# A change to a kernel

A Trainium2 kernel in raw Bass. Each change is traced through the code before it is run; then its result is given, and at the end why.

## The inputs

From the reference program:

~~~python
D_MODEL = 1024
BATCH = 1
SEQ = 256
DEPTH = 1
HEAD_DIM = 64
SWA_HEADS = 8
SWA_KV_HEADS = 2
SWA_WINDOW = 128
SWA_BLOCK = 128
RNN_WIDTH = D_MODEL
RNN_BLOCKS = 16
RNN_BLOCK_WIDTH = RNN_WIDTH // RNN_BLOCKS
RNN_CONV = 4
RGLRU_C = 8.0
MOBA_HEADS = 8
MOBA_BLOCK = 256
MOBA_TOPK = 3
NUM_BUCKETS = 32
MAX_DISTANCE = 2048
D_FF = 2816
FFN_CONV = 3
RMS_EPS = 1e-6
NEG_INF = -1e30
N_BRANCH = 3
SWA_Q = SWA_HEADS * HEAD_DIM
SWA_KV = SWA_KV_HEADS * HEAD_DIM
MOBA_W = MOBA_HEADS * HEAD_DIM
IN_WIDTHS = (SWA_Q, SWA_KV, SWA_KV, RNN_WIDTH, RNN_WIDTH, MOBA_W, MOBA_W, MOBA_W, N_BRANCH * D_MODEL)
IN_OFFSETS = tuple(sum(IN_WIDTHS[:i + 1]) for i in range(len(IN_WIDTHS) - 1))
D_IN = sum(IN_WIDTHS)
D_MIX = SWA_Q + RNN_WIDTH + MOBA_W
DEPTH_2 = 2
CTX_LEN = 256
GRID_W = 64
N_MIXERS = 3
DA_HEADS = 8
DA_HEAD_DIM = 64
DA_V_DIM = 2 * DA_HEAD_DIM
ROPE_F = DA_HEAD_DIM // 4
ROPE_THETA = 10000.0
Q_BLOCK = 128
FN_GROUPS = 8
FN_GROUP_DIM = D_MODEL // FN_GROUPS
HY_ORDER = 2
def setup_inputs(seed=0):
    out = dict(first_inputs(seed))
    for name, value in second_inputs(seed + 1).items():
        if name != "x":
            out[name + "_2"] = value
    return out
def setup_inputs(seed=0):
    import zlib
    import numpy as np
    out = dict(_drawn_inputs(seed))
    spreads = {}
    factors = {'norm_mix': 4.92,
     'norm_ffn': 2.797,
     'qnorm_a': 8.0,
     'knorm_a': 8.0,
     'sinks': 8.0,
     'rnn_conv_b': 7.89,
     'rnn_gate_a_b': 8.0,
     'rnn_gate_x_b': 8.0,
     'qnorm_c': 8.0,
     'knorm_c': 8.0,
     'ffn_conv_b': 5.825,
     'norm1_g_2': 8.0,
     'norm2_g_2': 3.003,
     'attn_lq1_2': 7.038,
     'attn_lk1_2': 8.0,
     'attn_subln_g_2': 6.664,
     'fnet_b_o_2': 4.639,
     'final_g_2': 2.834}
    for name, (base, spread) in spreads.items():
        noise = np.random.default_rng([zlib.crc32(name.encode()), seed]).standard_normal(out[name].shape)
        drawn = base * np.exp(spread * noise) if base else spread * noise
        out[name] = __import__('jax').numpy.asarray(drawn.astype(out[name].dtype))
    for name, factor in factors.items():
        out[name] = (out[name] * factor).astype(out[name].dtype)
    return out
~~~

## The kernel

This version passes the check below. Parts that the changes do not touch are left out, as marked.

~~~python
import math
from contextlib import ExitStack
import numpy as np
import concourse.bass as bass
from concourse import mybir
from concourse.alu_op_type import AluOpType as ALU
F = mybir.dt.float32
R = mybir.dt.float32r
I32 = mybir.dt.int32
ACT = mybir.ActivationFunctionType
AX = mybir.AxisListType.X
D = 1024
# ... lines 13 to 16 left out
FF1 = 2816
FF2 = 3584
NEXP = 8
# ... lines 20 to 26 stand in the diff
C_OHA, C_OHC, C_TRI, C_IOTA, C_EIDX, C_ONE = 2432, 2816, 3200, 3328, 3456, 3464
C_END = 3592
def t5_bucket(d):
# ... lines 30 to 85 left out
    def do(self, fn, *toks):
        self.wait(*toks)
        self.n += 1
        fn(self.eng).then_inc(self.sem, 1)
        return (self.sem, self.n)
# ... lines 91 to 97 left out
class Slots:
    pump = None
    def __init__(self, bufs):
        self.bufs, self.free, self.order = bufs, [[] for _ in bufs], list(range(len(bufs)))
    def busy(self):
        return not self.order
    def get(self):
        while self.busy() and Slots.pump():
            pass
        assert self.order, "every slot is in use"
        k = self.order.pop(0)
        return k, self.bufs[k], self.free[k]
    def put(self, k, *toks):
        assert k not in self.order
        self.free[k] = list(toks)
        self.order.append(k)
def build(nc, a, out, dbg=None):
    ctx = ExitStack()
    dbg = dbg or {}
    def sb(name, shape, dt=F, c=ctx):
        return c.enter_context(nc.sbuf_tensor(name, shape, dt))
    def sem(name):
        return ctx.enter_context(nc.semaphore(name))
    with ctx:
# ... lines 122 to 128 left out
        X = sb("X", [128, 8, S])
        cst = sb("cst", [128, 384])
        one = sb("one", [128, 128])
        vt = [sb(f"vt{i}", [128, 128]) for i in range(4)]
# ... lines 133 to 140 left out
        PG = PT = Slots(banks)
        MA = Slots(macc)
        SQ = Slots(sqb)
        RS = Slots(rst)
        s_raw = [sem(f"s_raw{i}") for i in range(NR + NX)]
        ident, bones, JJ = cst[:, C_ID:C_ID + 128], cst[:, C_BO:C_BO + 128], cst[:, C_J:C_J + 128]
        dma_sems = {}
        def load(name, pairs, *toks, q=pool):
            s = dma_sems.setdefault(name, [None, 0])
            if s[0] is None:
                s[0] = sem("d_" + name)
            q.wait(*toks)
            for o, i in pairs:
                s[1] += 16
                q.eng.dma_start(o, i).then_inc(s[0], 16)
            return (s[0], s[1])
        plan = []
# ... lines 158 to 164 left out
        def mslabs(w, g, which):
            return [("M", (which, g, k0), w[k0 * 512:(k0 + 1) * 512, g * 512:(g + 1) * 512]
                     .rearrange("(k p) n -> p k n", p=128), 4, 512) for k0 in range(2)]
        def mix(gs, ms):
            o, j = [], 0
            for i, g in enumerate(gs):
                o.append(g)
                while j < len(ms) and j < (i + 1) * len(ms) / len(gs):
                    o.append(ms[j])
                    j += 1
            return o + ms[j:]
# ... lines 176 to 179 left out
        z_cols = [0, 256, 512, 2816, 3072, 3328, 3584, 3840, 4096]
        for j in range(4):
            z_cols += [768 + 256 * j, 1792 + 256 * j]
        gcols = lambda cs: [4352 + 1024 * g + 256 * c for c in cs for g in range(3)]
        zs = lambda cols: [s for c in cols for s in gslabs(win, 8, c, ("z", c))]
        m0 = [s for g in range(4, 12) for s in mslabs(wmod, g, 0)]
        m1 = [s for g in range(12) for s in mslabs(ada[0], g, 1)]
# ... lines 187 to 207 stand in the diff
            r = []
            for tag, w in (("w1", a["moe_w1_2"][0, e]), ("w3", a["moe_w3_2"][0, e])):
                for k0 in range(2):
# ... lines 211 to 218 left out
        for i, (e, n) in enumerate(steps):
            plan += eslabs(e, n)
            if i:
                plan += dslabs(*steps[i - 1])
        plan += dslabs(*steps[-1])
        if "cut" in dbg:
            plan = plan[:dbg["cut"](plan)]
        where, used, wide, nxt, raw_free = [], {}, [None], [0], {}
        def place(i):
            while len(where) <= i:
# ... lines 229 to 236 left out
        def raw_view(i):
            _, _, src, nk, nc_ = plan[i]
            return raw[place(i)[0]][:, :nk * nc_].rearrange("p (k n) -> p k n", k=nk)
        def issue():
            while nxt[0] < len(plan):
                i = nxt[0]
                s, _, p = place(i)
# ... lines 244 to 246 left out
                sp.eng.dma_start(raw_view(i), plan[i][2]).then_inc(s_raw[s], 16)
                nxt[0] += 1
        def arrived(i):
# ... lines 250 to 256 stand in the diff
        lows, moe = [], [False]
        def flush_lows():
            while lows:
                lows.pop(0)()
        def prepare(i):
            kind, tag, src, nk, w = plan[i]
            if kind == "G":
                k = gcount[0] % NP
                gcount[0] += 1
                assert pair_free[k] is not None
                n = nk * w
                r, h, l = raw[place(i)[0]][:, :n], whi[k][:, :n], wlo[k][:, :n]
                th = act.do(lambda e: e.copy(h, r), arrived(i), pair_free[k])
                pf, pair_free[k] = pair_free[k], None
                pair_of[i] = k
                def low():
                    tl = dve.do(lambda e: e.tensor_tensor(l, r, h.bitcast(F), ALU.subtract), arrived(i), th, pf)
                    pair_tok[i] = raw_free[i] = [th, tl]
                    issue()
                lows.append(low)
                if moe[0]:
                    flush_lows()
                return
            else:
                which, g, k0 = tag
                v = raw_view(i)
                cs = [(which, {0: 0, 1: 8, 3: 8}[which])]
                if which == 1 and g < 4:
                    cs.append((2, 16))
                toks = []
                for dest, c0 in cs:
                    if k0 == 0:
                        kk, acc, fr = MA.get()
                        mstate[dest, g] = [kk, acc, fr]
                    kk, acc, t = mstate[dest, g]
                    for j in range(4):
                        sc = csil[:, c0 + k0 * 4 + j:c0 + k0 * 4 + j + 1]
                        if k0 == 0 and j == 0:
                            t = dve.do(lambda e, sc=sc, acc=acc: e.tensor_scalar(acc[:, :], v[:, 0, :], sc, None, ALU.mult),
                                       arrived(i), t, csil_tok)
                        else:
                            t = dve.do(lambda e, sc=sc, acc=acc, j=j: e.scalar_tensor_tensor(
                                out=acc[:, :], in0=v[:, j, :], scalar=sc, in1=acc[:, :], op0=ALU.mult, op1=ALU.add),
                                arrived(i), t)
                    mstate[dest, g][2] = t
                    toks.append(t)
                raw_free[i] = toks
            issue()
        mod_tok = {}
        def reduce_mod(i):
            which, g, k0 = plan[i][1]
            if k0 == 0:
                return
            for dest in [which] + ([2] if which == 1 and g < 4 else []):
                kk, acc, t = mstate.pop((dest, g))
                b, bank, fr = PT.get()
                for j in range(4):
                    f = lambda e, j=j, acc=acc, bank=bank: e.matmul(bank[:, j:j + 1], acc[:, j * 128:(j + 1) * 128],
                                                                    one[:, 0:1], start=True, stop=True)
                    if j < 3:
                        pe.run(f, t, fr, t_c)
                    else:
                        tp = pe.do(f)
                MA.put(kk, tp)
                bias = {0: vec("b_mod"), 1: vec("ada_b0"), 2: vec("ada_b0"), 3: vec("ada_b1")}[dest]
                td = dve.do(lambda e, g=g, bank=bank, dest=dest: e.tensor_tensor(
                    modT[dest][:, 4 * g:4 * g + 4], bank[:, 0:4], bias[:, 4 * g:4 * g + 4], ALU.add), tp, vec_tok)
                PT.put(b, td)
                mod_tok[dest, g] = td
        def advance(n):
# ... lines 327 to 335 stand in the diff
            skip_mods()
            i = pos[0]
            assert plan[i][1] == tag, (plan[i][1], tag)
            advance(i + 1)
# ... lines 340 to 345 stand in the diff
            l = wlo[k][:, :nk * w].rearrange("p (k n) -> p k n", k=nk)
            pos[0] += 1
# ... lines 348 to 354 stand in the diff
        running = [False]
        def pump():
            if running[0] or not (live or pending or urgent):
# ... lines 358 to 360 left out
        Slots.pump = pump
        def tick():
            flush_lows()
# ... lines 364 to 372 left out
        def step():
            while pending and len(live) < LIMIT[0]:
                live.append(pending.pop(0))
            for _ in range(min(RATE[0], len(live))):
# ... lines 377 to 382 left out
                while pending and len(live) < LIMIT[0]:
                    live.append(pending.pop(0))
        def drain():
            while live or pending or urgent:
                tick()
        def now(g):
            for _ in g:
# ... lines 390 to 397 left out
        def step_wait(xt, kk):
            if isinstance(xt, Chunks):
                while xt[kk] is None:
                    tick()
                pe.wait(xt[kk])
        def gemmT(tags_kts, xh, xl, xt, evac, two=None, keep=False):
            k_all = sum(k for _, k in tags_kts)
# ... lines 405 to 416 left out
            for n_, (tag, _) in enumerate(tags_kts):
# ... lines 418 to 451 left out
        vlist = [[("norm_mix", a["norm_mix"], 8), ("norm_ffn", a["norm_ffn"], 8), ("b_mod", a["b_mod"], 48),
# ... lines 453 to 459 left out
                 [("fcw2", a["ffn_conv_w"][:, 2:3, :], 44), ("fcb", a["ffn_conv_b"], 44), ("sub", a["attn_subln_g_2"], 1),
                  ("qa", a["qnorm_a"], 0), ("ka", a["knorm_a"], 0), ("qc", a["qnorm_c"], 0), ("kc", a["knorm_c"], 0)]]
        with ExitStack() as c0:
            vn = [sb(f"vn{i}", [128, 128], F, c0) for i in range(4)]
# ... lines 464 to 466 left out
            bias_dram = nc.dram_tensor("bias_rows", (16, 384), F, kind="Internal")
            crow = sb("crow", [24, 128], F, c0)
            t_cr = load("crow", [(crow[8 * n:8 * n + 8, :], ap) for n, ap in enumerate((
                a["c"].rearrange("o (n p) -> (o n) p", p=128), a["c_2"].rearrange("o (n p) -> (o n) p", p=128),
                a["c_ctx_2"].rearrange("(n p) -> n p", p=128)))], q=sp)
            t_c = load("cst", [(cst[:, :], a["consts"][:, 0:384]), (one[:, :], a["consts"][:, C_ONE:C_ONE + 128])], q=act)
# ... lines 473 to 479 stand in the diff
                for name, ap, n in vl:
                    vrows[name] = (ti, r0, max(n, 1))
                    if n == 0:
                        for hh_ in range(2):
                            pairs.append((vn[ti][r0:r0 + 1, hh_ * 64:hh_ * 64 + 64], ap))
# ... lines 485 to 487 left out
                    while len(flat.shape) > 2:
                        flat = flat.rearrange("a b c -> a (b c)")
# ... lines 490 to 501 stand in the diff
            def vec(name):
                ti, r0, n = vrows[name]
                return vt[ti][:, r0:r0 + n]
            x_tok = []
            def transpose_in(src, t_src, dst, toks=()):
                r = Chunks()
                for c in range(0, 8, 2):
                    b, bank, fr = PT.get()
                    for m in range(2):
                        for tb_ in range(2):
                            t = pe.do(lambda e, m=m, tb_=tb_, c=c, bank=bank: e.transpose(
                                bank[:, m * 256 + tb_ * 128:m * 256 + tb_ * 128 + 128],
                                src[:, tb_, (c + m) * 128:(c + m + 1) * 128], ident), fr, t_src, t_c)
                    tt = act.do(lambda e, c=c, bank=bank: e.copy(
# ... lines 516 to 519 left out
            class Stats:
# ... lines 521 to 523 left out
                def flush(self, last=False):
                    k, sq, t = self.q.pop(0)
                    for m in range(2):
                        st, sp_ = self.n == 0 and m == 0, last and m == 1
                        t = pe.do(lambda e, m=m, st=st, sp_=sp_, sq=sq: e.matmul(self.bank[:, 0:S], one[:, :], sq[:, m * S:(m + 1) * S],
                                                                          start=st, stop=sp_), t, self.fr, t_c)
# ... lines 530 to 544 left out
                def close(self, width):
                    while self.late:
                        tick()
                    while self.q:
# ... lines 549 to 552 left out
                    return k, r, act.do(lambda e: e.activation(r[:, 0:S], r[:, 0:S], ACT.Exp, scale=-0.5), t)
            xst = Stats()
            for r in transpose_in(xn, t_x, X):
# ... lines 556 to 569 stand in the diff
                       fr, t_r, t_r1)
            t2 = pe.do(lambda e: e.matmul(bank2[0:16, 0:384], rnat[0:33, :], oh[0:33, 384:768], start=True, stop=True), fr2)
            rows2 = sb("rrow2", [16, 384], F, c0)
            ta = act.do(lambda e: e.activation(rows[:, :], bank[0:16, 0:384], ACT.Copy, scale=8.0), t1)
# ... lines 574 to 576 left out
            t_bias = load("brow", [(bias_dram[0:8, :], rows[0:8, :]), (bias_dram[8:16, :], rows2[8:16, :])], ta, tb)
            init_fence = fence() + [t_bias]
        def split(dst_h, dst_l, src, toks, wfree=None):
            th = act.do(lambda e: e.copy(dst_h, src), toks, wfree)
            return [th, dve.do(lambda e: e.tensor_tensor(dst_l, src, dst_h.bitcast(F), ALU.subtract), toks, wfree, th)]
        def coeff(col, g, scale, mt):
            o = nA[:, col:col + 8]
            return o, dve.do(lambda e: e.scalar_tensor_tensor(out=o, in0=scale, scalar=1.0, in1=g, op0=ALU.add, op1=ALU.mult), mt, vec_tok)
        def modulate(x, rs, xtoks, A, At, shift, st, hh, hl, wfree):
# ... lines 586 to 595 left out
            for c in range(0, 8, 2):
                kt, tt, ft = SQ.get()
                t2s = []
                for m in range(2):
                    t1 = dve.do(lambda e, c=c, tt=tt, m=m: e.scalar_tensor_tensor(
                        out=tt[:, m * S:(m + 1) * S], in0=x[:, c + m, :], scalar=A[:, c + m:c + m + 1],
                        in1=r_, op0=ALU.mult, op1=ALU.mult), tr, At, ft, xtoks)
                    t2s.append(act.do(lambda e, c=c, tt=tt, m=m: e.activation(
                        hh[:, c + m, :], tt[:, m * S:(m + 1) * S], ACT.Identity, bias=shift[:, c + m:c + m + 1]), t1, st, wfree))
# ... lines 605 to 608 left out
            RS.put(k, t1)
            return toks
        c1 = ctx.enter_context(ExitStack())
        HH, HL = sb("HH", [128, 8, S], R, c1), sb("HL", [128, 8, S], R, c1)
# ... lines 613 to 615 left out
        o_tok = [[] for _ in range(16)]
        c2 = ctx.enter_context(ExitStack())
        KA, KC = sb("KA", [128, 2, S], F, c2), sb("KC", [128, 4, S], F, c2)
        VA, VC = sb("VA", [128, 2, 128], F, c2), sb("VC", [128, 2, 512], F, c2)
        BI = Slots([sb(f"bi{i}", [128, S], F, c2) for i in range(4)])
        SS = Slots([sb(f"ss{i}", [128, 384], F, c2) for i in range(3)])
        PTB = Slots([sb(f"ptb{i}", [128, 384], F, c2) for i in range(3)])
        st8 = Slots([sb(f"st{i}", [128, 16], F, c2) for i in range(4)])
        snk = sb("snk", [128, 16], F, c2)
        GW = Slots([sb(f"gw{i}", [128, 2, 2, 128], F, c2) for i in range(2)])
        clam = sb("clam", [128, 48], F, c2)
        RT = Slots([[sb(f"rt{i}_{n}", [128, 2, S], F, c2) for n in range(5)] for i in range(2)])
        t_snk = load("snk", [(snk[:, 0:8], a["sinks"].broadcast_to([128, 8]))], init_fence)
# ... lines 629 to 631 left out
        def load_gates(j):
# ... lines 633 to 635 left out
            return k, gw, load(f"gw{k}", prs, t_m, fr)
        L = vec("lam")
        cl = lambda i: clam[:, 8 * i:8 * i + 8]
        t = dve.do(lambda e: e.tensor_scalar(cl(1), L, -1.0, None, ALU.mult), vec_tok, init_fence)
# ... lines 640 to 654 left out
        A0, At0 = coeff(0, vec("norm_mix"), modT[0][:, 8:16], mod_tok[0, 3])
        h_tok = modulate(X, xrs, x_tok, A0, At0, modT[0][:, 0:8], mod_tok[0, 1], HH, HL, init_fence)
        z_ready = {}
        def norm_pair(bank, b, tok, dst, gains, n=512):
            while SQ.busy() or RS.busy():
# ... lines 660 to 663 left out
            while PT.busy() or RS.busy():
# ... lines 665 to 673 left out
            td = dve.do(lambda e: e.scalar_tensor_tensor(out=dst, in0=bank[:, 0:n], scalar=gains,
                                                         in1=r[:, 0:n], op0=ALU.mult, op1=ALU.mult), t, vec_tok, init_fence)
# ... lines 676 to 678 left out
        def norm_heads(dst, gains, key):
            def ev(bank, tok, b):
                def rest():
                    z_ready.setdefault(key, []).append((yield from norm_pair(bank, b, tok, dst, gains)))
# ... lines 683 to 688 left out
        b, bank, fr = PG.get()
# ... lines 690 to 731 left out
        def attention(h, q, k, v, toks, och, swa):
# ... lines 733 to 749 left out
            for qb, (o0, nk) in enumerate(spans):
                t1 = dve.do(lambda e: e.tensor_reduce(st[:, qb:qb + 1], bank[:, o0:o0 + nk], AX, ALU.max), t, fq, init_fence)
            if swa:
                t1 = dve.do(lambda e: e.tensor_scalar(st[:, 2:4], st[:, 0:2], -0.125, snk[:, 8 + h:9 + h], ALU.mult, ALU.min), t1, t_snk)
            else:
                t1 = dve.do(lambda e: e.tensor_scalar(st[:, 2:4], st[:, 0:2], -0.125, None, ALU.mult), t1)
# ... lines 756 to 915 left out
        c2 = ctx.enter_context(ExitStack())
# ... lines 917 to 931 left out
        for c in range(4):
# ... lines 933 to 960 left out
            t1 = tt2(gs[0], gs[0], gs[1], ALU.add, tts)
            t1 = tt2(gs[0], gs[0], gs[2], ALU.add, t1)
            t1 = split(HH[:, 2 * c:2 * c + 2, :], HL[:, 2 * c:2 * c + 2, :], gs[0], t1, hfree)
            mtok += [t1, t1]
# ... lines 965 to 979 left out
        r, mk, xst = residual(modT[0][:, 16:24], mod_tok[0, 5])
# ... lines 981 to 983 left out
        if dbg.get("stop") == "mix":
# ... lines 985 to 990 left out
        HH, HL = sb("HH2", [128, 8, S], R, c1), sb("HL2", [128, 8, S], R, c1)
        c2 = ctx.enter_context(ExitStack())
        FH, FL = sb("FH", [128, 22, S], R, c2), sb("FL", [128, 22, S], R, c2)
        A1, At1 = coeff(8, vec("norm_ffn"), modT[0][:, 32:40], mod_tok[0, 9])
        h_tok = modulate(X, xrs, x_tok, A1, At1, modT[0][:, 24:32], mod_tok[0, 7], HH, HL, hfree)
        UC = Slots([sb(f"uc{i}", [128, 2, S], F, c2) for i in range(3)])
        cw = lambda k, c: (vec("fcw01")[:, 44 * k + c:44 * k + c + 1] if k < 2 else vec("fcw2")[:, c:c + 1])
        f_tok = Chunks([None] * 22)
        def conv_ev(which, c):
            def ev(bank, tok, b):
                k_, u, fu = UC.get()
                for m in range(2):
                    ch = 22 * which + 2 * c + m
                    t = act.do(lambda e: e.activation(u[:, m, :], bank[:, m * S:(m + 1) * S], ACT.Identity,
                                                      bias=vec("fcb")[:, ch:ch + 1], scale=cw(2, ch)), tok, fu, hfree)
# ... lines 1006 to 1028 left out
        def split_later(toks, c, hh, hl, src, t, wf):
            hi, lo = hh[:, 2 * c:2 * c + 2, :], hl[:, 2 * c:2 * c + 2, :]
            th = act.do(lambda e: e.copy(hi, src), t, wf)
            yield
            tl = dve.do(lambda e: e.tensor_tensor(lo, src, hi.bitcast(F), ALU.subtract), t, wf, th)
            toks[2 * c] = toks[2 * c + 1] = [th, tl]
        c3 = ctx.enter_context(ExitStack())
        cn, cT = sb("cn", [128, 1, 1024], F, c3), sb("cT", [128, 8, S], F, c3)
        def context():
            ct = Chunks([[] for _ in range(8)])
            wf = hfree
            for tb_ in range(2):
                t_x = load("cn", [(cn[:, 0, :], a["ctx_2"][0, tb_ * 128:(tb_ + 1) * 128, :])], wf)
                yield
                yield
                for c in range(0, 8, 4):
                    while PT.busy():
                        yield
                    b, bank, fr = PT.get()
                    for j in range(4):
                        t = pe.do(lambda e: e.transpose(bank[:, j * 128:(j + 1) * 128], cn[:, 0, (c + j) * 128:(c + j + 1) * 128], ident), fr, t_x)
                    wf = t
                    t = act.do(lambda e: e.copy(cT[:, c:c + 4, tb_ * 128:tb_ * 128 + 128], bank[:, :].rearrange("p (j t) -> p j t", j=4)), t, hfree)
# ... lines 1052 to 1055 left out
            while PT.busy():
                yield
            st_ = Stats()
            for c in range(0, 8, 2):
                while SQ.busy():
                    yield
                st_.add(cT[:, c:c + 2, :], ct[c])
# ... lines 1063 to 1068 stand in the diff
            while len(SQ.order) < 3:
                yield
            ctx_tok.extend(modulate(cT, rs, ct, Ac, Act_, modT[2][:, 0:8], mod_tok[2, 1], HHc, HLc, hfree))
# ... lines 1072 to 1077 left out
        r, mk, xst = residual(modT[0][:, 40:48], mod_tok[0, 11])
# ... lines 1079 to 1087 left out
        c2 = ctx.enter_context(ExitStack())
        Ax, Axt = coeff(24, vec("n10"), modT[1][:, 8:16], mod_tok[1, 3])
        h_tok = modulate(X, xrs, x_tok, Ax, Axt, modT[1][:, 0:8], mod_tok[1, 1], HH, HL, hfree)
# ... lines 1091 to 1095 left out
        t_cs = load("cs", [(cs[:, 0:512], a["consts"][:, C_COS:C_COS + 512]), (rot, a["consts"][:, C_ROT:C_ROT + 128])], cfree)
        z_ready = {}
        def rope(c, dst, tz, key):
            while PT.busy() or SQ.busy():
# ... lines 1100 to 1106 left out
            for m in range(2):
                t1 = tt2(z[:, m * S:(m + 1) * S], bank[:, m * S:(m + 1) * S], cs[:, 256:512], ALU.mult, t, t_cs, fz)
            PT.put(b, t1)
            for m in range(2):
                t2 = tt2(dst[:, m, :], dst[:, m, :], cs[:, 0:256], ALU.mult, t, t_cs)
            t3 = tt2(dst, dst, zz, ALU.add, t1, t2)
            SQ.put(k, t3)
            z_ready[key, c] = t3
        def q_ev(c):
            def ev(bank, tok):
                tz = act.do(lambda e: e.copy(Q2[:, 2 * c:2 * c + 2, :], bank[:, :].rearrange("p (m t) -> p m t", m=2)), tok, cfree)
# ... lines 1118 to 1120 left out
        def k_ev(c):
            def ev(bks, tok):
                tz = [act.do(lambda e: e.copy(K2[:, 2 * c + m, :], bks[m][:, :]), tok, cfree) for m in range(2)]
# ... lines 1124 to 1128 left out
        t_l = load("lq", [(lq[:, n, :], a[nm].broadcast_to([128, 64])) for n, nm in
# ... lines 1130 to 1134 left out
        t = act.do(lambda e: e.activation(lt[:, 2:4], lt[:, 0:2], ACT.Exp), t)
        t_lm = dve.do(lambda e: e.scalar_tensor_tensor(out=lt[:, 4:5], in0=lt[:, 2:3], scalar=lam_init, in1=lt[:, 3:4],
                                                       op0=ALU.add, op1=ALU.subtract), t)
# ... lines 1138 to 1151 stand in the diff
                    yield
                kp, pp, fp = PP.get()
                ks, s, fs = ST.get()
                bks = []
                for n in range(2):
                    r0 = 64 * n
                    b, bank, fr = PT.get()
                    t = pe.do(lambda e: e.matmul(bank[:, :], Q2[r0:r0 + 64, h, qb * 128:qb * 128 + 128],
                                                 K2[r0:r0 + 64, h, :], start=True, stop=True), fr, tq)
                    bks.append((b, bank))
                yield
# ... lines 1163 to 1169 stand in the diff
                    PT.put(b, te)
                yield
                t = dve.do(lambda e: e.reciprocal(s[:, 6:8], s[:, 4:6]), te)
                t = tt2(s[:, 8:9], s[:, 7:8], LAM, ALU.mult, t, t_lm)
                t = dve.do(lambda e: e.tensor_scalar(pp[:, 1, :], pp[:, 1, :], s[:, 8:9], None, ALU.mult), t)
                t = dve.do(lambda e: e.scalar_tensor_tensor(out=pp[:, 0, :], in0=pp[:, 0, :], scalar=s[:, 6:7], in1=pp[:, 1, :],
# ... lines 1176 to 1188 stand in the diff
            yield
            while PT.busy():
                yield
            b, bank, fr = PT.get()
            for j in range(4):
                tp = pe.do(lambda e: e.matmul(bank[:, 0:S], V2[:, j, h * 128:(h + 1) * 128], at[:, j, :], start=(j == 0), stop=(j == 3)),
                           fr, t, z_ready["v", h // 2])
            AT.put(ka, tp)
            while SQ.busy():
# ... lines 1198 to 1201 left out
            to = act.do(lambda e: e.copy(Q2[:, h, :], bank[:, 0:S]), tp)
            PT.put(b, to)
            yield
            while PT.busy() or RS.busy():
# ... lines 1206 to 1217 left out
        for c in range(4):
# ... lines 1219 to 1226 left out
            z_ready["v", c] = []
            for n in range(2):
                tt = act.do(lambda e: e.copy(V2[:, 2 * n:2 * n + 2, 256 * c:256 * c + 256],
                                             bb[n][1][:, :].rearrange("p (b n) -> p b n", b=2)), (t, t2)[n], cfree)
                PG.put(bb[n][0], tt)
                z_ready["v", c].append(tt)
# ... lines 1233 to 1241 left out
        r, mk, xst = residual(modT[1][:, 16:24], mod_tok[1, 5])
# ... lines 1243 to 1250 left out
        c2 = ctx.enter_context(ExitStack())
        HH, HL = sb("HH4", [128, 8, S], R, c2), sb("HL4", [128, 8, S], R, c2)
        FH, FL = sb("FH4", [128, 28, S], R, c2), sb("FL4", [128, 28, S], R, c2)
        UC = Slots([sb(f"ud{i}", [128, 2, S], F, c2) for i in range(2)])
        A1, At1 = coeff(32, vec("n20"), modT[1][:, 32:40], mod_tok[1, 9])
        h_tok = modulate(X, xrs, x_tok, A1, At1, modT[1][:, 24:32], mod_tok[1, 7], HH, HL, hfree)
# ... lines 1257 to 1279 left out
        r, mk, xst = residual(modT[1][:, 40:48], mod_tok[1, 11])
# ... lines 1281 to 1288 left out
        c2 = ctx.enter_context(ExitStack())
        FX = sb("FX", [128, 8, S], F, c2)
        FN = sb("FN", [128, 2, 8, 256], F, c2)
        HH, HL = sb("HH5", [128, 8, S], R, c2), sb("HL5", [128, 8, S], R, c2)
        fcs = sb("fcs", [128, 1280], F, c2)
        t_f = load("fcs", [(fcs[:, :], a["consts"][:, C_FD:C_FD + 1280])], hfree)
        A1, At1 = coeff(40, vec("n11"), modT[3][:, 8:16], mod_tok[3, 3])
        def norm_full(dst, rs, A, At, shift, st, toks, wf):
            k, r, t = rs
            o = Chunks()
            for c in range(8):
                t1 = dve.do(lambda e, c=c: e.scalar_tensor_tensor(out=dst[:, c, :], in0=X[:, c, :], scalar=A[:, c:c + 1],
                                                                  in1=r[:, 0:S], op0=ALU.mult, op1=ALU.mult), t, toks, At, wf)
                if shift is not None:
                    t1 = act.do(lambda e, c=c: e.activation(dst[:, c, :], dst[:, c, :], ACT.Identity, bias=shift[:, c:c + 1]), t1, st)
# ... lines 1304 to 1341 left out
        c2 = ctx.enter_context(ExitStack())
# ... lines 1343 to 1346 left out
        RK = sb("RK", [128, 2, 8], F, c2)
        CN = sb("CN", [128, 64], F, c2)
# ... lines 1349 to 1414 left out
        b, bank, fr = PT.get()
# ... lines 1416 to 1423 left out
        for j in range(3):
            sj = CN[:, 24 + 8 * j:32 + 8 * j]
            t1 = dve.do(lambda e: e.tensor_scalar(sj, CN[:, 16:24], float(j + 1), None, ALU.is_equal), t)
            t1 = tt2(sj, sj, CN[:, 8:16], ALU.mult, t1)
            t1 = dve.do(lambda e: e.tensor_tensor_reduce(CN[:, 56:64], sj, eix, 1.0, 0.0, ALU.mult, ALU.add, CN[:, 49 + j:50 + j]), t1, t_ov)
            t1 = dve.do(lambda e: e.tensor_scalar(CN[:, 49 + j:50 + j], CN[:, 49 + j:50 + j], -1.0, 8.0, ALU.mult, ALU.add), t1)
            t1 = dve.do(lambda e: e.tensor_scalar(CN[:, 49 + j:50 + j], CN[:, 49 + j:50 + j], 7.0, None, ALU.min), t1)
            for tb_ in range(2):
                t1 = dve.do(lambda e: e.tensor_tensor_reduce(CN[:, 56:64], sj, RK[:, tb_, :], 1.0, -float(CAP), ALU.mult, ALU.add,
                                                             OV[:, tb_, j:j + 1]), t1, tr, hfree)
                t1 = dve.do(lambda e: e.tensor_tensor_reduce(CN[:, 56:64], sj, ro(tb_, 7), 1.0, 0.0, ALU.mult, ALU.add,
# ... lines 1435 to 1454 left out
        PG, PT = Slots(banks[0:4]), Slots(banks[4:6])
        PG.free, PT.free = fb[0:4], fb[4:6]
        def gather(cols, rk, off, gate, m0):
# ... lines 1458 to 1469 left out
            for c in range(8):
# ... lines 1471 to 1477 left out
                t1 = act.do(lambda e, c=c, bank=bank: e.copy(xh[:, c, :], bank[:, 0:256]), t, fx, mfree)
# ... lines 1479 to 1498 left out
        def up(G, n_in, tags):
# ... lines 1500 to 1518 left out
            t1 = act.do(lambda e: e.activation(hb[:, :], res[0][1][:, :], ACT.Silu), res[0][2], fh, mfree)
            PG.put(res[0][0], t1)
            t2 = tt2(hb[:, :], res[1][1][:, :], hb[:, :], ALU.mult, t1, res[1][2])
            PG.put(res[1][0], t2)
            return kh, hb, t2
        def turn(kh, hb, th):
            b, bank, fr = PT.get()
            for j in range(4):
                t = pe.do(lambda e, j=j, bank=bank: e.transpose(bank[:, j * 128:(j + 1) * 128], hb[:, j * 128:(j + 1) * 128], ident), fr, th)
# ... lines 1528 to 1552 left out
        def collect(G, n_in, t):
            gs = G["gsl"][:, n_in:n_in + 1]
            tl = []
            for half in range(2):
                sl = slice(half * 512, half * 512 + 512)
                th = act.do(lambda e, half=half, sl=sl: e.activation(YH[:, sl], YB[half][:, :], ACT.Copy, scale=gs), t, G["tg"], state["ys"], mfree)
                tl.append(dve.do(lambda e, half=half, sl=sl: e.scalar_tensor_tensor(
                    out=YL[:, sl], in0=YB[half][:, :], scalar=gs, in1=YH[:, sl].bitcast(F), op0=ALU.mult, op1=ALU.subtract), th, state["ys"], mfree))
            state["yfree"] = tl
            return tl + [th]
# ... lines 1563 to 1578 left out
        def run_experts(order, gathers, extra=False):
# ... lines 1580 to 1584 left out
            for (e, n) in order:
                G = gathers[e // 2]
# ... lines 1587 to 1601 left out
            (pe_, pn), _ = prev
# ... lines 1603 to 1606 left out
        def release(late, t, gathers):
            G, n_in, _, e = late
# ... lines 1609 to 1616 left out
        flush_lows()
# ... lines 1618 to 1621 left out
        main = (pe, act, dve)
        n_over = nc.values_load(CI[0:1, 0:1], min_val=0, max_val=3)
        pe, act, dve = (Queue(q.eng, sem("s_over_" + n)) for q, n in zip(main, ("pe", "act", "dve")))
# ... lines 1625 to 1631 stand in the diff
            ring.free = [[] for _ in ring.bufs]
        state = {"yfree": [], "ys": [], "mo": []}
        ovt = lambda n, tb_, j, o: OV[:, tb_, o + j:o + j + 1] if n == 0 else OV[:, tb_, 3:4]
        for j in range(3):
            with nc.If(n_over > j):
                ex = nc.sync.value_load(CI[0:1, 1 + j:2 + j], min_val=0, max_val=7)
                eu = [a[f"moe_w{w}_2"] for w in (1, 3)]
                for n in range(8):
                    if n < 7:
                        for tag, w in (("w1", eu[0]), ("w3", eu[1])):
                            for k0 in range(2):
                                src = w[0, bass.ds(ex, 1), k0 * 512:(k0 + 1) * 512, n * 512:(n + 1) * 512]
                                plan.append(("G", (tag, 0, n, k0), src.rearrange("a (k p) n -> p (a k) n", p=128), 4, 512))
                    if n:
                        for k0 in range(2):
                            r0 = (n - 1) * 512 + k0 * 256
                            src = a["moe_w2_2"][0, bass.ds(ex, 1), r0:r0 + 256, :]
                            plan.append(("G", ("w2", 0, n - 1, k0), src.rearrange("a (k p) n -> p (a k) n", p=128), 2, 1024))
                issue()
                G = gather(None, lambda n, tb_: ovt(n, tb_, j, 0), 0, lambda n, tb_: ovt(n, tb_, j, 4), None)
# ... lines 1652 to 1660 left out
        for ring in (PG, PT, SQ, RS):
            ring.free = [[] for _ in ring.bufs]
        xst, tx = Stats(), []
        for c in range(8):
            tx.append(dve.do(lambda e, c=c: e.scalar_tensor_tensor(out=X[:, c, :], in0=MO[:, c, :], scalar=modT[3][:, 40 + c:41 + c],
                                                                   in1=X[:, c, :], op0=ALU.mult, op1=ALU.add), dve.now(), mod_tok[3, 11]))
# ... lines 1667 to 1669 left out
        fin = norm_full(X, xrs, vec("fing"), vec_tok, None, None, tx, None)
# ... lines 1671 to 1673 left out
def finish(v):
    nc, pe, act, dve, pool, sp = (v[k] for k in ("nc", "pe", "act", "dve", "pool", "sp"))
    PT, X, ident, load, fence, out = (v[k] for k in ("PT", "X", "ident", "load", "fence", "out"))
# ... lines 1677 to 1679 left out
    with c:
        toks = []
        for tb in range(2):
            for c4 in range(0, 8, 4):
                b, bank, fr = PT.get()
                for j in range(4):
                    t = pe.do(lambda e, j=j, c4=c4, tb=tb, bank=bank: e.transpose(
                        bank[:, j * 128:(j + 1) * 128], X[:, c4 + j, tb * 128:tb * 128 + 128], ident), fr, v["x_tok"])
# ... lines 1688 to 1690 left out
        t_out = load("out", [(out[0, tb * 128:(tb + 1) * 128, :], o[:, tb, :]) for tb in range(2)], toks, q=sp)
# ... lines 1692 to 1698 left out
def kernel(**inputs):
# ... lines 1700 to 1703 left out
    for name in _USED:
        v = np.ascontiguousarray(inputs[name])
        arrays[f"in_{name}"] = v
        aps[name] = nc.dram_tensor(f"in_{name}", v.shape, mybir.dt.from_np(v.dtype), kind="ExternalInput").ap()
    v = constants()
    arrays["in_consts"] = v
    aps["consts"] = nc.dram_tensor("in_consts", v.shape, F, kind="ExternalInput").ap()
    out = nc.dram_tensor("out_0", (1, S, D), F, kind="ExternalOutput").ap()
# ... lines 1712 to 1714 left out
~~~

## The check

Each version is built for the chip and then run in the instruction-level simulator with its race detector on. The run must end, and the outputs must be finite and agree with the reference within bounds. A version can fail by a data race, a semaphore race, a deadlock, NaN or inf, wrong values, a read of memory that it has not written, or a refusal by the build. The simulator fills memory that was never written with NaN and refuses most reads of bytes that still belong to an earlier tile.

## Change 1, to the kernel above

~~~diff
--- before.py
+++ after.py
@@ -20,7 +20,7 @@
 NR = 4
 NX = 1
 NP = 3
-LOOK = 2
+LOOK = 3
 CAP = 128
 C_ID, C_BO, C_J, C_ROT = 0, 128, 256, 512
 C_COS, C_SIN, C_FD, C_FL = 640, 896, 1152, 1408
@@ -187,21 +187,21 @@
         m3 = [s for g in range(12) for s in mslabs(ada[1], g, 3)]
         for g in (0, 1, 2, 3):
             plan += mslabs(wmod, g, 0)
-        plan += mix(zs(z_cols[:9]), m0[:6])
-        plan += zs(z_cols[9:] + gcols((0, 1)))
+        plan += mix(zs(z_cols[:9]), m0[:8])
+        plan += mix(zs(z_cols[9:] + gcols((0, 1))), m0[8:12])
         bs = [s for c in range(4) for s in gslabs(wbr, 16, 256 * c, ("br", c))]
         bs += [s for c in range(4) for s in gslabs(wout, 8, 256 * c, ("out", c))]
-        plan += mix(zs(gcols((2, 3))) + bs[:-2], m0[6:] + m1[:8]) + bs[-2:]
+        plan += mix(zs(gcols((2, 3))) + bs[:-2], m0[12:] + m1[:4]) + bs[-2:]
         us = [s for c in range(11) for s in gslabs(wup, 8, 256 * c, ("ug", c)) + gslabs(wup, 8, FF1 + 256 * c, ("uv", c))]
         ds_ = [s for c in range(4) for s in gslabs(wdn, 22, 256 * c, ("dn", c))]
-        plan += us
-        plan += mix(ds_, m1[8:14])
+        plan += mix(us, m1[4:8])
+        plan += mix(ds_, m1[8:16])
         q2 = [s for c in range(4) for j in (4 + c, 8 + c, c) for s in gslabs(wqkv, 8, 256 * j, ("qkv", j))]
         q2 += [s for c in range(4) for s in gslabs(wo2, 8, 256 * c, ("wo", c))]
-        plan += mix(q2, m1[14:])
+        plan += mix(q2, m1[16:] + m3[:12])
         ff = [s for c in range(14) for s in gslabs(f1, 8, 256 * c, ("f1", c)) + gslabs(f3, 8, 256 * c, ("f3", c))]
         ff += [s for c in range(4) for s in gslabs(f2, 28, 256 * c, ("f2", c))]
-        plan += mix(ff, m3)
+        plan += mix(ff, m3[12:])
         plan += [s for c in range(4) for s in gslabs(fwo, 8, 256 * c, ("fn", c))]
         first_moe = [len(plan)]
         def eslabs(e, n):
@@ -250,7 +250,7 @@
             s, c, _ = place(i)
             return (s_raw[s], 16 * c)
         pair_free = [[] for _ in range(NP)]
-        pair_of, gcount = {}, [0]
+        pair_of, gcount, taken = {}, [0], [0]
         pair_tok = {}
         pos, ahead = [0], [0]
         mstate = {}
@@ -327,9 +327,17 @@
             while ahead[0] < min(n, len(plan)):
                 prepare(ahead[0])
                 ahead[0] += 1
+        def look_ahead():
+            while ahead[0] < len(plan) and gcount[0] - taken[0] < LOOK:
+                kind, tag = plan[ahead[0]][:2]
+                if kind == "M" and tag[2] == 0 and len(MA.order) < 2:
+                    return
+                prepare(ahead[0])
+                ahead[0] += 1
         def skip_mods():
             while pos[0] < len(plan) and plan[pos[0]][0] == "M":
-                advance(pos[0] + 1 + LOOK)
+                advance(pos[0] + 1)
+                look_ahead()
                 reduce_mod(pos[0])
                 pos[0] += 1
         def take(tag):
@@ -340,6 +348,7 @@
             if i not in pair_tok:
                 flush_lows()
             k = pair_of[i]
+            taken[0] += 1
             pe.wait(pair_tok[i])
             nk, w = plan[i][3], plan[i][4]
             h = whi[k][:, :nk * w].rearrange("p (k n) -> p k n", k=nk)
@@ -348,7 +357,7 @@
             return i, h, l, nk
         def done(i, tok):
             pair_free[pair_of[i]] = [tok]
-            advance(i + 1 + LOOK)
+            look_ahead()
             skip_mods()
         live, pending, urgent = [], [], []
         LIMIT = [2]
@@ -473,7 +482,7 @@
             issue()
             b, bank, fr = PT.get()
             t = pe.do(lambda e: e.transpose(bank[:, 0:24], crow[:, :], ident[0:24, 0:24]), t_cr, t_c)
-            pairs = []
+            pairs, npair = [], []
             t_ms = [dve.do(lambda e, i=i: e.memset(vn[i][:, :], 0.0)) for i in range(4)]
             for ti, vl in enumerate(vlist):
                 r0 = 0
@@ -490,12 +499,14 @@
                     pairs.append((vn[ti][r0:r0 + n, :], flat.rearrange("o (n p) -> (o n) p", p=128)))
                     r0 += n
                 assert r0 <= 128
+                npair.append(len(pairs))
             csil_tok = act.do(lambda e: e.activation(csil[:, :], bank[:, 0:24], ACT.Silu), t)
             PT.put(b, csil_tok)
+            t_v = load("vec", pairs[:npair[0]], t_ms, q=act)
+            t_v1 = load("vec1", pairs[npair[0]:npair[1]], t_ms)
             xn = sb("xn", [128, 2, 1024], F, c0)
             t_x = load("xn", [(xn[:, tb_, :], a["x"][0, tb_ * 128:(tb_ + 1) * 128, :]) for tb_ in range(2)], q=act)
-            t_v = load("vec", pairs[:12], t_ms, q=act)
-            t_v2 = load("vec2", pairs[12:], t_ms)
+            t_v2 = load("vec2", pairs[npair[1]:], t_ms)
             t_r = load("rel", [(rnat[0:32, :], a["rel_bias"]), (oh[0:33, :], a["consts"][0:33, C_OHA:C_OHA + 768])])
             t_r1 = pool.do(lambda e: e.memset(rnat[32:64, :], 1.0))
             t_eps = dve.do(lambda e: e.memset(eps_c[:, :], EPS))
@@ -556,14 +567,18 @@
                 c = len(r) - 2
                 xst.add(X[:, c:c + 2, :], r[-1])
             x_tok = r
-            b, bank, fr = PT.get()
-            for i in range(4):
-                t = pe.do(lambda e, i=i: e.transpose(bank[:, i * 128:(i + 1) * 128], vn[i][:, :], ident), fr, t_v, t_v2, t_c)
-            for i in range(4):
-                vec_tok = act.do(lambda e, i=i: e.copy(vt[i][:, :], bank[:, i * 128:(i + 1) * 128]), t)
-            PT.put(b, vec_tok)
             xrs = xst.close(D)
+            def vec_tiles(tiles):
+                b, bank, fr = PT.get()
+                for i, tl in tiles:
+                    t = pe.do(lambda e, i=i: e.transpose(bank[:, i * 128:(i + 1) * 128], vn[i][:, :], ident), fr, tl, t_c)
+                for i, _ in tiles:
+                    t1 = act.do(lambda e, i=i: e.copy(vt[i][:, :], bank[:, i * 128:(i + 1) * 128]), t)
+                PT.put(b, t1)
+                return t1
+            vec_tok = vec_tiles([(0, t_v)])
             skip_mods()
+            vec_tok = vec_tiles([(1, t_v1), (2, t_v2), (3, t_v2)])
             b, bank, fr = PT.get()
             b2, bank2, fr2 = PT.get()
             t1 = pe.do(lambda e: e.matmul(bank[0:16, 0:384], rnat[0:33, :], oh[0:33, 0:384], start=True, stop=True),
@@ -1063,6 +1078,8 @@
                 yield
             while RS.busy():
                 yield
+            while (2, 3) not in mod_tok:
+                yield
             Ac, Act_ = coeff(16, vec("n10"), modT[2][:, 8:16], mod_tok[2, 3])
             rs = st_.close(D)
             yield
@@ -1138,14 +1155,13 @@
         LAM = lt[:, 4:5]
         t_sg = dve.do(lambda e: e.tensor_scalar(lt[:, 5:6], vec("sub"), 1.0 - lam_init, None, ALU.mult), vec_tok, t_lm)
         SUBG = lt[:, 5:6]
-        PP = Slots([sb(f"pp{i}", [128, 2, 512], F, c2) for i in range(2)])
+        PP = Slots([sb(f"pp{i}", [128, 2, 512], F, c2) for i in range(3)])
         AT = Slots([sb(f"at{i}", [128, 4, S], F, c2) for i in range(2)])
         ST = Slots([sb(f"sr{i}", [128, 12], F, c2) for i in range(2)])
         a_tok = [None] * 8
         def da_head(h):
-            while ("q", h // 2) not in z_ready or ("k", h // 2) not in z_ready or AT.busy():
-                yield
-            ka, at, fa = AT.get()
+            while ("q", h // 2) not in z_ready or ("k", h // 2) not in z_ready:
+                yield
             tq = [z_ready["q", h // 2], z_ready["k", h // 2]]
             for qb in range(2):
                 while PP.busy() or ST.busy() or len(PT.order) < 2:
@@ -1163,7 +1179,6 @@
                 for n, (b, bank) in enumerate(bks):
                     t = dve.do(lambda e: e.tensor_reduce(s[:, n:n + 1], bank[:, :], AX, ALU.max), t, fs, cfree)
                 t = dve.do(lambda e: e.tensor_scalar(s[:, 2:4], s[:, 0:2], -0.125, None, ALU.mult), t)
-                yield
                 for n, (b, bank) in enumerate(bks):
                     te = act.do(lambda e: e.activation(pp[:, n, :], bank[:, :], ACT.Exp, bias=s[:, 2 + n:3 + n], scale=0.125,
                                                        accum_out=s[:, 4 + n:5 + n]), t, fp, cfree)
@@ -1176,13 +1191,14 @@
                                                             op0=ALU.mult, op1=ALU.subtract), t)
                 ST.put(ks, t)
                 yield
-                while PT.busy():
+                while PT.busy() or (qb == 0 and AT.busy()):
                     yield
+                if qb == 0:
+                    ka, at, fa = AT.get()
                 b, bank, fr = PT.get()
                 for j in range(4):
                     tp = pe.do(lambda e: e.transpose(bank[:, j * 128:(j + 1) * 128], pp[:, 0, j * 128:(j + 1) * 128], ident), fr, t)
                 PP.put(kp, tp)
-                yield
                 t = act.do(lambda e: e.copy(at[:, :, qb * 128:qb * 128 + 128], bank[:, :].rearrange("p (j q) -> p j q", j=4)),
                            tp, fa if qb == 0 else None, cfree)
                 PT.put(b, t)
@@ -1625,7 +1641,7 @@
         s_raw = [sem(f"s_over_raw{i}") for i in range(NR + NX)]
         plan, raw_free, where, used = [], {}, [], {}
         wide[0], nxt[0], first_moe[0] = [], 0, 0
-        pos[0] = ahead[0] = gcount[0] = 0
+        pos[0] = ahead[0] = gcount[0] = taken[0] = 0
         pair_free = [[] for _ in range(NP)]
         for ring in (PG, PT, XH, PB, PTT, GS, HB, TT):
             assert len(ring.order) == len(ring.bufs)
~~~

### Trace

1. Hunks in order.
   - `LOOK` 2→3; `NP=3` pairs and `NR=4` raw slots stay.
   - The plan is remixed: `m0` and `m3` slabs move earlier, `m1[4:8]` later.
   - A `taken` counter is added, and `look_ahead()` replaces `advance(... + LOOK)` in `skip_mods` and `done`; `take` counts.
   - Small vectors load by tile: `t_v`, `t_v1` (new semaphore `d_vec1`), `t_v2`.
   - `vec_tiles` transposes tile 0 before `skip_mods()` and tiles 1..3 after it.
   - `context` waits for `(2, 3)` in `mod_tok`.
   - `PP` gets a third buffer (+4 KiB per partition), `AT.get` moves into `qb == 0`, and two yields go.
   - `taken` is reset in the overflow part.

2. Pair buffers. `prepare` asserts `pair_free[k] is not None`, with `k = gcount % 3`. `done` frees the pair, then `look_ahead` runs while `gcount - taken < 3`. First trip: taken 0, so G number 0, 1, 2 fill pairs 0, 1, 2. After `take`/`done` of the first, 3-1=2, and number 3 goes into pair 0, just freed. A middle trip and the last behave alike, the last bounded by `len(plan)`. Two takes before a `done` would trip the assert, but those loops are left out.

3. Vector tiles. `npair` gets the length of `pairs` after each list, so `pairs[:npair[0]]` is tile 0, the next slice tile 1, the rest tiles 2 and 3. Each load waits `t_ms`, the memsets. `skip_mods` reduces `which == 0`, whose bias `b_mod` is in list 0. The later `vec_tok` is a later count of the same act semaphore. These bytes are written before they are read.

4. Order of the moduli. `m1[:8]` (g 0..3) now ends inside `mix(us, m1[4:8])`; the fourth M follows the 17th G of 22. `context` yields until `(2, 3)` exists, which closes its read. `mod_tok[1,5]` comes from `m1[8:12]` with `ds_`, and `mod_tok[1,9]` from `m1[16:20]` with `q2`. Each is reduced before its use.

5. Attention. `AT.get` is reached only when neither `PT` nor `AT` is busy, with no yield between test and get. `fa` is used at `qb == 0`, and `ka` and `at` persist to `qb == 1`. A head waiting for `AT` holds one of the three `PP` buffers. The third `PP` adds 4096 bytes; the total cannot be formed from the printed lines.

6. Size of `MA`, needed for the look-ahead. Old plan: `mix(zs(gcols((2, 3))) + bs[:-2], m0[6:] + m1[:8])`. If one raw slab holds 2048 columns (8×256 or 4×512), this is 16 G against 18 M, so it runs M G M G. At M(1, g0, k0=1), old `advance(pos + 3)` prepared the next G and M(1, g1, 0) before `reduce_mod` returned g0's accumulators. Both groups use two, so `MA` has at least four.

7. First `skip_mods` with four accumulators. Indices 0..7 are M; then `mix` of nine G with eight M gives G8 M9 G10 M11 G12.
   - pos 0: `advance(1)` prepares M0; `look_ahead` does M1..M5, leaving one free, and returns at M6.
   - pos 1 reduces g0: two free.
   - pos 2: M6, M7, G8; M9 meets one free and returns.
   - pos 3 reduces g1.
   - pos 4: M9, G10, M11, G12, and `gcount` reaches 3.
   
   A larger `MA` only reaches G12 sooner. Three `low` closures are pending.

8. Does G12 need raw bytes that are still held? With four slots, index 12 takes the slot of index 8. The extra slot seems tied to `wide` and `first_moe`, but `place` is left out. G8's `raw_free` is set only inside `low()`. So G12's DMA cannot be put on the sp queue until `flush_lows` runs, while `th = act.do(... arrived(i) ...)` for G12 already stands on act.

9. Could this resolve itself? On its own, yes: act waits, DVE later runs low(8), and sp loads G12. The question is whether DVE meets, before low(8), a wait on an act token placed behind G12's copy. `skip_mods` contains no `flush_lows`, and `reduce_mod` waits the old `vec_tok`, which is ahead of that copy. Next, `vec_tok = vec_tiles([(1, t_v1), (2, t_v2), (3, t_v2)])` puts act copies behind it. Then `t = dve.do(lambda e: e.tensor_scalar(cl(1), L, -1.0, ...), vec_tok, init_fence)` makes DVE wait for those copies.

10. The first printed flush after that is in `take` or `tick`, during the first projection. `Slots.pump` returns without work unless something is live, pending or urgent, and none is started in the printed lines here. The Trainium skill's PSUM page states that ScalarE and VectorE queues are strict FIFO. The cycle is therefore: DVE `cl(1)` waits act's vector copy; that copy sits behind G12's copy, which waits its DMA; the DMA waits low(8); low(8) sits behind `cl(1)` on DVE.

11. The old code on this path: `advance(pos + 3)` prepared G8 at pos 6 and only M9 at pos 7. M9 reuses the slot of M5, whose `raw_free` was already set, so no copy waited for a pending `low`. The change opens the cycle.

12. Another place of the same kind: `mix(q2, m1[16:] + m3[:12])` is 20 M over 16 G, starting G M M G M. The last M reuses the first G's slot on DVE. Ticks inside `gemmT` would flush first, but those lines are left out. The overflow reset of `taken` matches `gcount`, and each appended plan ends balanced.

13. Weighing. The likeliest failure is the wait cycle of steps 7 to 10, on every schedule if pre-expert slabs rotate over four slots and no left-out line flushes. Second comes space for `PP`. Vector loads, moduli and overflow close. The forecast is a hang near the start, with doubt from the unseen `place` and setup lines.

Verdict before the run: it deadlocks (chance of passing: 39 in 100).

### Result

The version deadlocked.

~~~text
DeadlockException: Deadlock detected!
simulate(): machine quiescent with 15 timeline(s) still parked — deadlock:
  Core 0: DVE waits for PL, PL waits for ACT, ACT waits for SP, SP waits for DVE.
  The program has branches, so an instruction said to be still to come may never run.
  Core 0: DVE is stuck at I-332 (TensorScalarPtr, kernel.py:644): d_snk (Sem118) is 0 and must be >= 16. PL
~~~

## Trying a fix

Steps 7 to 10 found this cycle. `d_snk` at 0 of 16 stops DVE line 644, likely just before `cl(1)`: PL holds `t_snk`'s load for `init_fence`. The text is cut at "PL". `prepare` needs the slab's DMA issued first, which also covers step 12's mixes.

~~~diff
--- before.py
+++ after.py
@@ -260,4 +260,6 @@
                 lows.pop(0)()
         def prepare(i):
+            if nxt[0] <= i:
+                flush_lows()
             kind, tag, src, nk, w = plan[i]
             if kind == "G":
~~~

When a slab has no DMA yet, the pending `low` closures are put on DVE, set `raw_free` and call `issue()`, so the load stands on SP before any copy or multiply waits for it. Each `low` waits only on instructions already queued, so no new cycle is expected. No buffer is added. The left-out `place` and `issue` lines, and a race or slot fault in the attention part that the hang hid, remain the risks. Chance of passing: 85 in 100.

The patched version passed the check.

The run confirms that no wait cycle is left on the paths it took in the simulator; no chip ran it. The patch cures the fault and keeps every line of the change. It gives up some deferral: `flush_lows()` queues all pending low parts, not only the one that frees the slot. "PL holds `t_snk`'s load for `init_fence`" names too late a place: `load("brow", ..., ta, tb)` holds Pool earlier. "Steps 7 to 10 found this cycle" says too much: they found the ACT, SP and DVE links, and not Pool's part. The cover of step 12's mixes was not tested alone.

## Why change 1 failed

The rule comes from the code: an instruction in an in-order queue may wait for a load that is issued later only if the work that frees the load's slot does not itself stand, through any chain of queues and waits, behind that instruction. Here G12's copy waits for a load that needs low(8), and low(8) stands on DVE behind a wait that leads through Pool back to that copy. Before the change the fixed distance of `LOOK = 2` kept these preparations short of a slab whose slot waited for a deferred `low()`. `look_ahead()` counts pairs and free accumulators, and never asks whether the load was issued. The VectorE and ScalarE queues are strict FIFO by the Trainium skill's PSUM page, so a chip should hang too (not run).

The trace in hindsight. The forecast was right. Steps 7 and 8 decided it: the count to G12, and G12's load behind G8's pending `low()`.

Steps 9 and 10 are false in making `cl(1)` the DVE instruction that closes the cycle, though `cl(1)` does depend on act's vector copy and low(8) is queued behind it. DVE stopped earlier, in an instruction likely among the left-out lines just after the `snk` load. Step 10's cycle therefore lacks Pool: `ta` sits behind G12's copy, and the `brow` load that waits for it keeps Pool from the `snk` load.

Steps 6 and 8 rested on a guessed slab size and on the left-out `place`; the ACT, SP, DVE links agree with them. Step 12's similar place goes through the same patched lines of `prepare`. The patched version's pass settles step 2's doubt about two takes and the space doubt of step 5.

To carry over. When a look-ahead is deepened or counted differently, check for each slab it prepares that the slab's load is already issued. If it is not, check that the deferred step which frees its slot will not be queued behind anything that depends on the copy or multiply that waits for the load.
